# A change to a kernel

A Trainium2 kernel in Tile. Each change is traced through the code before it is run; then its result is given, and at the end why.

## The inputs

From the reference program:

~~~python
D_MODEL = 1024
BATCH = 1
SEQ = 2048
DEPTH = 1
DEC_BATCH = 8
DEC_SEQ = 16
PAST_LEN = 512
CHUNK = 64
D_MIX = 2 * D_MODEL
HEAD_DIM = 64
D_A = 3 * D_MIX // 8
H_A = D_A // HEAD_DIM
R_W = 64
R_A = 64
GN_EPS = 64e-5
D_B = 3 * D_MIX // 8
H_B = D_B // HEAD_DIM
N_GROUPS = 2
HPG = H_B // N_GROUPS
D_STATE = 128
CONV_W = 4
CONV_DIM = D_B + 2 * N_GROUPS * D_STATE
D_C = D_MIX - D_A - D_B
H_C = D_C // HEAD_DIM
SB_BLOCK = 128
W_SHIFT = 3 * D_A + R_W + R_A
O1 = W_SHIFT
O2 = O1 + D_A
O3 = O2 + D_B
O4 = O3 + CONV_DIM
O5 = O4 + H_B
O6 = O5 + D_C
O7 = O6 + D_C
O8 = O7 + D_C
N_IN = O8 + D_C
IN_SPLITS = (O1, O2, O3, O4, O5, O6, O7, O8)
kernel_name = 'hybrid_rwkv7_mamba2_stickbreaking_stream_step'
_first_inputs = setup_inputs
_narrow_inputs = setup_inputs
~~~

The reference program's inputs, by name, type and shape:

~~~text
x_prompt: float32 [1, 2048, 1024]
x_sample: float32 [8, 16, 1024]
state_rwkv: float32 [1, 8, 12, 64, 64]
state_rwkv_shift: float32 [1, 8, 1, 2432]
state_ssm: float32 [1, 8, 12, 64, 128]
state_conv: float32 [1, 8, 3, 1280]
cache_sb_k: float32 [1, 8, 8, 512, 64]
cache_sb_v: float32 [1, 8, 8, 512, 64]
norm_w: float32 [1, 1024]
w_in: float32 [1, 1024, 7308]
w_out: float32 [1, 2048, 1024]
rwkv_mu: float32 [1, 2432]
rwkv_w0: float32 [1, 768]
rwkv_w2: float32 [1, 64, 768]
rwkv_a0: float32 [1, 768]
rwkv_a2: float32 [1, 64, 768]
rwkv_k_k: float32 [1, 768]
rwkv_k_a: float32 [1, 768]
rwkv_r_k: float32 [1, 12, 64]
rwkv_ln_w: float32 [1, 768]
rwkv_ln_b: float32 [1, 768]
ssm_conv_w: float32 [1, 4, 1280]
ssm_conv_b: float32 [1, 1280]
ssm_dt_bias: float32 [1, 12]
ssm_A_log: float32 [1, 12]
ssm_D: float32 [1, 12]
ssm_norm_w: float32 [1, 768]
sb_q_norm_w: float32 [1, 64]
sb_k_norm_w: float32 [1, 64]
~~~

## The kernel

This version passes the check below. Parts that the changes do not touch are left out, as marked.

~~~python
import math
from contextlib import ExitStack
import concourse.bass as bass
import concourse.tile as tile
from concourse import mybir
F32 = mybir.dt.float32
F32R = mybir.dt.float32r
BF16 = mybir.dt.bfloat16
I32 = mybir.dt.int32
AF = mybir.ActivationFunctionType
ALU = mybir.AluOpType
AX = mybir.AxisListType
PSUM = bass.MemoryType.PSUM
DRAM = bass.MemoryType.DRAM
D = 1024
SEQ = 2048
# ... lines 17 to 28 left out
class Unit:
    def __init__(self, g, c0, n):
# ... lines 31 to 34 left out
        self.nch = n // 64
        self.tag = "s" if self.np == 0 else ""
class Group:
# ... lines 38 to 40 left out
        self.nt = self.n // 128
        self.tiles = [(128 * i, p0 + 128 * i if 128 * i < np_ else None) for i in range(self.nt)]
# ... lines 43 to 47 left out
    def segs(self, c0, n):
        r = []
        if c0 < self.np:
            r.append((c0, min(n, self.np - c0), self.tok(c0)))
        if c0 + n > self.np:
            a = max(c0, self.np)
            r.append((a, c0 + n - a, self.tok(a)))
        return r
GROUPS = [
    Group(0, 512, True, [320, 320], [256, 256, 128]),
    Group(512, 512, False, [512], [256, 256]),
    Group(1024, 512, False, [512], [256, 256]),
    Group(1536, 512, False, [512], [256, 256]),
]
UN = 256
# ... lines 63 to 68 stand in the diff
        self.report = None
        self.old = set()
    def engine(self, e, eng):
        plan = self
# ... lines 73 to 80 left out
    def take(self, e, nm, f, a, k):
        outs = [k[x] for x in ("out", "accum_out") if k.get(x) is not None]
        ins = [x for y, x in k.items() if y not in ("out", "accum_out") and hasattr(x, "tensor")]
        aps = [x for x in a if hasattr(x, "tensor")]
        if "out" not in k:
            outs.append(aps.pop(0))
        self.ops.append((e, nm, f, a, k, outs, ins + aps))
    def region(self, ap):
        pat, off = ap.ap, ap.offset
        dram = ap.space == DRAM
# ... lines 91 to 113 left out
    def cost(self, e, nm, a, k, outs, ins):
# ... lines 115 to 127 left out
        return (0.05 if any(x.space == PSUM for x in ins) else 0.093) + n / 1200 + 0.093 * small
# ... lines 129 to 132 left out
    def emit(self):
        self.on = False
        ops, N = self.ops, len(self.ops)
        self.ops = []
        preds = [set() for _ in range(N)]
        acc = {}
        rings, tiles, touched = {}, {}, {}
        written = set(o.name for op in ops for o in op[5])
        fresh = [[] for _ in range(N)]
        first, begins = {}, [set() for _ in range(N)]
        for i, (e, nm, f, a, k, outs, ins) in enumerate(ops):
            for w, aps in ((False, ins), (True, outs)):
                for ap in aps:
# ... lines 146 to 148 left out
                    if tag is not None and ap.space != DRAM:
                        if name not in tiles:
                            tiles[name] = (tag, t.tag_meta.bufs)
                            touched[name] = set()
                            if name not in self.old:
                                fresh[i].append(name)
                                first[name] = i
                        if first.get(name, i) != i:
                            begins[i].add(first[name])
                        touched[name].add(i)
# ... lines 159 to 164 stand in the diff
                        j, p0, p1, m, w2 = x
                        if (w or w2) and p0 < r[2] and r[1] < p1 and m & r[3] and j != i:
                            preds[i].add(j)
                            if w and r[1] <= p0 and p1 <= r[2] and m & ~r[3] == 0:
                                continue
                        keep.append(x)
                    keep.append((i, r[1], r[2], r[3], w))
                    acc[name] = keep
        begins = [b - p for b, p in zip(begins, preds)]
        cost = [self.cost(*op[:2], *op[3:]) for op in ops]
        succ = [[] for _ in range(N)]
        for i, ps in enumerate(preds):
            for j in ps:
                succ[j].append(i)
        soft = [[] for _ in range(N)]
        for i, ps in enumerate(begins):
            for j in ps:
                soft[j].append(i)
        eng = [op[0] for op in ops]
        load = [op[1] == "dma_start" for op in ops]
        lag = lambda j, i: self.OTHER["Y"] if load[j] else self.LAG[eng[j]].get(eng[i], self.OTHER[eng[j]])
        order = {}
        for i in range(N):
            for x in fresh[i]:
                order.setdefault(tiles[x][0], []).append(x)
        free, nexts, left = {}, {}, {x: len(s) for x, s in touched.items()}
        for tag, xs in order.items():
            n = max(b for t, b in tiles.values() if t == tag)
            held = sum(1 for x, (t, b) in tiles.items() if t == tag and x in self.old)
            free[tag] = [(0.0, None)] * (n - held)
            nexts[tag] = 0
        todo = [len(p) + len(b) for p, b in zip(preds, begins)]
        ready = [0.0] * N
        clock = dict.fromkeys("TSVGY", 0.0)
        hw = dmac = 0.0
        lists = {e: [] for e in "TSVGY"}
        for i in range(N):
            if not todo[i]:
# ... lines 203 to 208 stand in the diff
                c = clock[e]
                for i in l:
                    t = ready[i]
                    ok = True
                    for x in fresh[i]:
                        tag = tiles[x][0]
                        if order[tag][nexts[tag]] != x or not free[tag]:
                            ok = False
                            break
# ... lines 218 to 223 stand in the diff
                        best = kx
            assert best, "no instruction can go on"
            t, i = best
# ... lines 227 to 229 left out
            for x in fresh[i]:
                tag = tiles[x][0]
                _, old = free[tag].pop(0)
# ... lines 233 to 236 left out
            if load[i]:
                clock[e] = t + cost[i]
                n, run = self.dma(ops[i][5][0], ops[i][6][0])
                if e == "Y":
                    hw = max(hw, t) + 0.46
                dmac = max(dmac, (hw if e == "Y" else clock[e]) + 0.65) + max(0.055, n * (2 if run < 512 else 1) / 360e3)
                end[i] = dmac
# ... lines 244 to 249 stand in the diff
                    ready[j] = max(ready[j], end[i] + lag(i, j) if d else t)
                    if not todo[j]:
                        lists[eng[j]].append(j)
            for ap in {x.name for x in ops[i][5] + ops[i][6]}:
                if ap in left:
                    left[ap] -= 1
                    if not left[ap]:
                        tag = tiles[ap][0]
                        if tag in free:
                            free[tag].append((max(end[j] + self.OTHER["Y" if load[j] else eng[j]] for j in touched[ap]), ap))
                            free[tag].sort(key=lambda x: x[0])
        self.old |= set(tiles)
        if self.report:
            self.report(ops, preds, start, end, clock, cost)
        ins, prev = {}, {}
        for i in seq:
            e, nm, f, a, k = ops[i][:5]
# ... lines 267 to 279 left out
def _build(ctx, tc, nc, A, O):
    plan = Plan(tc)
    V, S, G, T, Y = (plan.engine(e, x) for e, x in zip("VSGTY", (nc.vector, nc.scalar, nc.gpsimd, nc.tensor, nc.sync)))
    cp = ctx.enter_context(tc.tile_pool(name="const", bufs=1))
    ph = ExitStack()
    cp1 = ph.enter_context(tc.tile_pool(name="const1", bufs=1))
# ... lines 286 to 298 stand in the diff
        return ap.bitcast(F32)
    def const(shape, name, dt=F32, pool=cp1):
        return pool.tile(shape, dt, name=name)
    ident = const([128, 128], "ident", pool=cp)
    G.memset(ident, 1.0)
    G.affine_select(out=ident, in_=ident, pattern=[[-1, 128]], compare_op=ALU.is_equal, fill=0.0,
                    base=0, channel_multiplier=1)
    identb = const([128, 128], "identb", BF16, cp)
    V.tensor_copy(identb, ident)
    def trn(out, in_):
        k = in_.shape[0]
        T.transpose(out, in_, ident[0:k, 0:k])
# ... lines 311 to 335 left out
    for h in range(2):
        o = 64 * h
        V.tensor_copy(gmP[o:o + 64, 64:128], tri[o:o + 64, o:o + 64])
        V.tensor_tensor(gmP[o:o + 64, 0:64], tri[o:o + 64, o:o + 64], ident[o:o + 64, o:o + 64], ALU.subtract)
# ... lines 340 to 378 left out
    trn(p[:, 0:128], vrow)
# ... lines 380 to 434 left out
    with stg as st:
# ... lines 436 to 440 left out
        trn(p[:, 0:128], a[:, 0, :])
        trn(p[:, 128:152], a[0:24, 1, :])
# ... lines 443 to 448 left out
        trn(p[:, 0:120], b[:, 0, :])
        trn(p[:, 120:240], b[:, 1, :])
        V.tensor_copy(cvS, p[:, 0:240])
    def small_rsqrt(ss, n, scale, eps, tag):
# ... lines 453 to 455 left out
        V.tensor_scalar(m, ss, scale, eps, ALU.mult, ALU.add)
# ... lines 457 to 462 left out
    def split(raw, hi, lo, eng_hi=None, eng_lo=None):
        (eng_hi or S.copy)(hi, raw)
# ... lines 465 to 470 left out
    def wsplit(raw, hi, lo, eng):
        S.copy(hi, raw)
        eng.tensor_tensor(lo, raw, f32(hi), ALU.subtract)
        return hi, lo
    def wload(cols):
        res = []
        for half in range(2):
# ... lines 478 to 480 left out
            res.append([x.rearrange("p (k c) -> p k c", c=128) for x in wsplit(raw, hi, lo, G)])
        return res
    def wload_n(spec):
        n = sum(c for _, c in spec)
        res = []
        for q in range(4):
# ... lines 487 to 493 left out
            res.append([x.rearrange("p (k c) -> p k c", c=n) for x in wsplit(raw, hi, lo, G)])
        return n, res
    def dense_t(h, w, c, n):
        hh, hl = h
        p = pd()
# ... lines 499 to 504 left out
    def dense_n(h, w, c):
        hh, hl = h
        n, ws = w
        p = pd()
# ... lines 509 to 514 left out
    def project_ab(t, nt, half, tiles, acc, xtile):
        n = 128 * nt
        cq = slice(512 * half, 512 * half + 512)
        ps = [acc() for _ in range(nt)]
        for k in range(12):
            if k % 2 == 0:
                raw, oh, ol = [x[:, 0:2 * n].rearrange("p (k t) -> p k t", k=2) for x in tiles()]
                Y.dma_start(raw, oT[k:k + 2, :, t:t + n].rearrange("k p t -> p k t"))
                S.copy(oh, raw)
# ... lines 524 to 566 left out
    def sb_piece(g, h, kind, j):
# ... lines 568 to 572 left out
        for b in range(0, g.nt, 2):
# ... lines 574 to 604 left out
            if kind != "v":
                dst = qS if kind == "q" else kS
# ... lines 607 to 668 left out
    def rwkv_pre(g, h, pool):
# ... lines 670 to 672 left out
        for u in g.pieces:
            n = u.n
            c = slice(u.c0, u.c0 + n)
# ... lines 676 to 704 left out
    def rwkv_prep(g, u, d, D, lo, pr, pool, NB, w2):
        n, np_, nch, ncp = u.n, u.np, u.nch, u.ncp
        ws, as_ = lo
        cu = slice(u.c0, u.c0 + n)
# ... lines 709 to 711 left out
        NT = 1 if g.s else 2
        def tmp(nm):
            return pool.tile([128, UN], F32, name=nm, tag=nm, bufs=NT)
        sq = tmp("sq")
        S.activation(sq[:, :n], k_s, AF.Square, scale=vc(V_KK + pr))
        p = pg()
        nw = n // 128
        for i in range(nw):
            mm(p[:, 2 * i:2 * i + 2], sq[:, 128 * i:128 * i + 128], sel)
# ... lines 721 to 724 left out
        S.copy(rb[:, 0:nw], r2[:, 0:2 * nw].rearrange("p (a h) -> p a h", h=2).unsqueeze(3).to_broadcast([128, nw, 2, 64]))
        p = pg()
        for i in range(nw):
            trn(p[:, 128 * i:128 * i + 128], rb[:, i].rearrange("p h a -> p (h a)"))
# ... lines 729 to 733 left out
        c = tmp("sq")
        S.activation(c[:, :n], p[:, :n], AF.Tanh, bias=vh(V_W0 + pr), scale=0.5)
        S.activation(c[:, :n], c[:, :n], AF.Identity, bias=1.0)
# ... lines 737 to 744 left out
        S.activation(a[:, :n], p[:, :n], AF.Tanh, bias=vh(V_A0 + pr), scale=0.5)
        EL = ELS = ELl = None
        if np_:
            EL = pool.tile([128, UN // 64, 65], F32, name="EL", tag="EL", bufs=NT)
            G.memset(EL[:, :, 0:1], 1.0)
            S.activation(EL[:, 0:ncp, 1:65], c[:, :np_].rearrange("p (c t) -> p c t", t=64), AF.Exp, scale=-KAPPA / 2)
            ELl = pool.tile([128, UN // 64], F32, name="ELl", tag="ELl", bufs=NB)
            G.tensor_copy(ELl[:, 0:ncp], EL[:, 0:ncp, 64])
        if u.s:
            ELS = pool.tile([128, 8, 17], F32, name="ELS", tag="ELS", bufs=1)
            G.memset(ELS[:, :, 0:1], 1.0)
            S.activation(ELS[:, :, 1:17], c[:, np_:n].rearrange("p (b t) -> p b t", t=16), AF.Exp, scale=-KAPPA / 2)
        EN = c
        S.activation(EN[:, :n], c[:, :n], AF.Exp, scale=KAPPA / 2)
        ba = tmp("ba")
        V.scalar_tensor_tensor(ba[:, :n], a[:, :n], 1.0, k_s, ALU.add, ALU.mult)
        S.activation(a[:, :n], a[:, :n], AF.Identity, bias=kahn[:, pr:pr + 1], scale=vh(V_KA + pr))
        km = a
        V.scalar_tensor_tensor(km[:, :n], a[:, :n], 1.0, k_s, ALU.add, ALU.mult)
        ST = pool.tile([128, nch, 2, 128], F32, name="ST", tag="ST" + u.tag, bufs=nb)
        BK = pool.tile([128, nch, 128], F32, name="BK", tag="BK", bufs=NT)
        for h in range(2):
            o = slice(64 * h, 64 * h + 64)
            nkk = kkn[o, pr:pr + 1]
            hkk = vech[o, V_KK + pr:V_KK + pr + 1]
            if np_:
                c3 = lambda x: x[o, :np_].rearrange("p (c t) -> p c t", t=64)
                V.scalar_tensor_tensor(ST[o, 0:ncp, h, 0:64], c3(q), nkk, EL[o, 0:ncp, 0:64], ALU.mult, ALU.mult)
                (G if h else V).tensor_tensor(ST[o, 0:ncp, h, 64:128], c3(r_s), EL[o, 0:ncp, 1:65], ALU.mult)
            if u.s:
                c4 = lambda x: x[o, np_:n].rearrange("p (c b t) -> p c b t", b=4, t=16)
                e4 = ELS[o].rearrange("p (c b) t -> p c b t", b=4)
                for c_ in range(2):
                    V.scalar_tensor_tensor(ST[o, ncp + c_, h, 0:64].rearrange("p (b t) -> p b t", t=16), c4(q)[:, c_],
                                           nkk, e4[:, c_, :, 0:16], ALU.mult, ALU.mult)
                    V.tensor_tensor(ST[o, ncp + c_, h, 64:128].rearrange("p (b t) -> p b t", t=16), c4(r_s)[:, c_],
                                    e4[:, c_, :, 1:17], ALU.mult)
# ... lines 782 to 785 left out
        GB = pool.tile([128, nch, 128], F32, name="GB", tag="GB" + u.tag, bufs=nb)
        mk = gmS if u.s else gmP
        m = nch
        p = [pg(), pg()]
        for c_ in range(m):
            for h in range(2):
                o = slice(64 * h, 64 * h + 64)
                mm(p[h][:, 128 * c_:128 * c_ + 128], BK[o, c_, :], ST[o, c_, h, :])
        for h in range(2):
            o, q_ = slice(64 * h, 64 * h + 64), slice(64 - 64 * h, 128 - 64 * h)
            p3 = p[h][:, 0:128 * m].rearrange("p (c t) -> p c t", t=128)
            mb = lambda x: mk[x].unsqueeze(1).to_broadcast([64, m, 128])
            V.tensor_tensor(GB[o, 0:m, :], p3[o], mb(o), ALU.mult)
            V.tensor_tensor(ST[q_, 0:m, h, :], p3[q_], mb(q_), ALU.mult)
        BKn = pool.tile([128, nch, 128], F32, name="BKn", tag="BKn" + u.tag, bufs=nb)
        RV = pool.tile([128, nch, 2, 64], F32, name="RV", tag="RV" + u.tag, bufs=nb)
        p = pg()
        for c_ in range(m):
            trn(p[:, 128 * c_:128 * c_ + 128], BK[:, c_, :])
        S.copy(BKn, p[:, 0:128 * m].rearrange("p (c k) -> p c k", k=128))
        for c0 in range(0, nch + 1, 4):
            m = min(4, nch + 1 - c0)
            p = pg()
            for c_ in range(m):
                trn(p[:, 128 * c_:128 * c_ + 128], v_f[:, 64 * (c0 + c_):64 * (c0 + c_) + 128])
            p3 = p[:, 0:128 * m].rearrange("p (c k) -> p c k", k=128)
            e = min(m, nch - c0)
            if e > 0:
                S.copy(RV[64:128, c0:c0 + e, 0, :], p3[64:128, 0:e, 0:64])
            f = 1 if c0 == 0 else 0
            S.copy(RV[0:64, c0 + f - 1:c0 + m - 1, 1, :], p3[0:64, f:m, 64:128])
# ... lines 817 to 822 left out
        d.update(EL=ELl, ELS=ELS, ST=ST, GB=GB, BKn=BKn, RV=RV, bo=bo)
    def rwkv_inv(g, uds, ix, pool):
        da, dd = dA[ix], dD[ix]
        c0, n = uds[0][0].c0 // 64, sum(u.nch for u, _ in uds)
        nb = 1 if g.s else 2
        for u, d in uds:
            Y.dma_start(chunk_view(da, u.c0 // 64, u.nch), d["GB"][:, 0:u.nch, 0:64])
# ... lines 830 to 844 left out
        for src, dst in ((DN, dd[0]), (DX, dd[1])):
            for i in range(4):
                Y.dma_start(diag_view(dst, c0, n, i), src[2 * n * i:2 * n * i + 2 * n])
        for u, d in uds:
            Dt = pool.tile([128, u.nch, 64], F32, name="Dt", tag="Dt" + u.tag, bufs=1 if u.tag else 2)
            Y.dma_start(Dt, chunk_view(dd[1], u.c0 // 64, u.nch))
# ... lines 851 to 853 left out
            Dn = pool.tile([128, u.nch, 64], F32, name="Dn", tag="Dn", bufs=2)
            Y.dma_start(Dn, chunk_view(dd[0], u.c0 // 64, u.nch))
            V.tensor_tensor(d["GB"][:, :, 0:64], d["GB"][:, :, 0:64],
                            offd.unsqueeze(1).to_broadcast([128, u.nch, 64]), ALU.mult)
            d.update(Dn=Dn, Dt=Dt)
    def rwkv_inv2(u, d, pool, NB):
        if u.s:
            return
        GB, Dn, Dt = d["GB"], d["Dn"], d["Dt"]
        nq = u.nch
        U = Dn
        p = pg()
        for c_ in range(nq):
            for h in range(2):
                o = slice(64 * h, 64 * h + 64)
                mm(p[o, 64 * c_:64 * c_ + 64], GB[o, c_, 0:64], Dn[o, c_, :])
        S.copy(U, p[:, 0:64 * nq].rearrange("p (c t) -> p c t", t=64))
        Tt = pool.tile([128, nq, 64], F32, name="Tt", tag="Tt", bufs=NB)
        R = Dt
        for k in range(3):
            p = pg()
            for c_ in range(nq):
                for h in range(2):
                    o = slice(64 * h, 64 * h + 64)
                    mm(p[o, 64 * c_:64 * c_ + 64], U[o, c_, :], R[o, c_, :])
            V.tensor_tensor(Tt, p[:, 0:64 * nq].rearrange("p (c t) -> p c t", t=64), Dt, ALU.add)
            R = Tt
# ... lines 881 to 887 stand in the diff
                G.tensor_copy(RV[hs[h], 0, h, :], Spp[hs[h], pr, :])
        Sn = None
        if u.s:
# ... lines 891 to 903 stand in the diff
                    G.memset(RV[hs[h], c_, h, :], 0.0)
                    for x in range(2):
                        for b in range(4):
                            t_ = slice(64 * x + 16 * b, 64 * x + 16 * b + 16)
                            G.tensor_copy(SM[hs[h], b, t_], ST[hs[h], c_, h, t_])
            for h in range(2):
                o = hs[h]
                mm(zp[o, 0:64], ST[:, c_, h, 0:64], RV[:, c_, h, :], True, not smp)
                if smp:
                    for b in range(4):
                        mm(zp[o, 0:64], SM[o, b, 0:64], S0T[o, 4 * cs + b, :], False, b == 3)
            Z = pool.tile([128, 64], F32, name="Z", tag="Z", bufs=3)
# ... lines 916 to 935 stand in the diff
                for h in range(2):
                    if c_ < u.ncp - 1:
# ... lines 938 to 947 stand in the diff
                    V.tensor_tensor(rvm, RV[:, c_, h, :].unsqueeze(1).to_broadcast([128, 4, 64]),
                                    rm4.unsqueeze(2).to_broadcast([128, 4, 64]), ALU.mult)
                    mm(up[hs[h], 0:256], BKn[:, c_, 64 * h:64 * h + 64], rvm.rearrange("p b v -> p (b v)"))
                sl = slice(4 * cs, 4 * cs + 4)
                u3 = up[:, 0:256].rearrange("p (b v) -> p b v", v=64)
# ... lines 953 to 981 stand in the diff
        G.tensor_tensor(o[:, :n], o[:, :n], gate[:, u.c0:u.c0 + n], ALU.mult)
        for c, k, t in g.segs(u.c0, n):
            Y.dma_start(oT[pr, :, t:t + k], o[:, c - u.c0:c - u.c0 + k])
    def rwkv_states_in(pr, pool):
        S0T = pool.tile([128, 8, 64], F32, name="S0T", tag="S0T", bufs=1)
        for q in range(2):
# ... lines 988 to 991 left out
            p = py()
            for b in range(4):
                trn(p[:, 64 * b:64 * b + 64], raw[:, b, :])
            S.copy(S0T[:, 4 * q:4 * q + 4, :], p[:, 0:256].rearrange("p (b v) -> p b v", v=64))
        return S0T
    def rwkv_states_out(pr, Sn, pool):
        for q in range(2):
            res = pool.tile([64, 4, 128], F32, name="s1r", tag="s0r", bufs=1)
            p = py()
            for b in range(4):
                trn(p[0:64, 128 * b:128 * b + 128], Sn[:, 4 * q + b, :])
            S.copy(res, p[0:64].rearrange("p (b k) -> p b k", k=128))
# ... lines 1004 to 1006 left out
    def stage_rwkv(g, h, pool, NB, fill):
        lo = rwkv_pre(g, h, pool)
        ds = [[dict() for _ in g.units] for pr in range(6)]
        Ds = [dict() for pr in range(6)]
        def dense(pr, nms):
            if pr < 6:
                rwkv_dense(g, h, pr, pool, nms, Ds[pr])
        us = [u for u in g.units if not u.s]
        smp = [(len(us), u) for u in g.units if u.s]
        todo = [(pr, k) for pr in range(6) for k in range(len(us))]
        w2 = {}
        def prep(i):
            if i < len(todo):
                pr, k = todo[i]
# ... lines 1021 to 1025 left out
                for u, d in uds:
                    rwkv_prep(g, u, d, Ds[pr], lo, pr, pool, NB, w2[pr])
                rwkv_inv(g, uds, pr % NSCR, pool)
        def inv2(i):
# ... lines 1030 to 1035 stand in the diff
            S0T = None
            if k == 0 and smp:
                S0T = rwkv_states_in(pr, pool)
                uds = [(u, ds[pr][j]) for j, u in smp] + uds
            for u, d in uds:
# ... lines 1041 to 1047 stand in the diff
        prep(0)
        prep(1)
        dense(1, "krv")
        prep(2)
        dense(0, "g")
        inv2(0)
        for i in range(len(todo)):
            pr, k = todo[i]
            inv2(i + 1)
            chain(i)
            if k == 0:
                prep(i + 3)
                dense(pr + 2, "kv")
            else:
# ... lines 1062 to 1067 stand in the diff
        nt = g.nt
        x = dtv[:, 0:nt, :]
        e = pool.tile([128, 5, 12], F32, name="dte", tag="dte", bufs=1)
        V.tensor_scalar(e[:, 0:nt], x, 80.0, None, ALU.min)
# ... lines 1072 to 1087 left out
        at = pool.tile([12, 640], F32, name="at", tag="at", bufs=1)
        for i0 in range(0, nt, 4):
            p = pg()
            m = min(4, nt - i0)
            for i in range(m):
                trn(p[0:12, 128 * i:128 * i + 128], acs[:, i0 + i, :])
# ... lines 1094 to 1097 left out
    def conv_block(g, u_, p, kb, pool, out):
# ... lines 1099 to 1103 left out
        S.copy(u[:, 3:3 + np_], p[:, 0:np_])
        S.activation(t[:, :n], p[:, :n], AF.Identity, bias=vh(V_CB + kb), scale=w(3))
# ... lines 1106 to 1108 left out
        if u_.s:
# ... lines 1110 to 1114 left out
            S.copy(u2[:, :, 3:19], p[:, np_:n].rearrange("p (b t) -> p b t", t=16))
# ... lines 1116 to 1118 left out
        s = pool.tile([128, g.pn], F32, name="cs", tag="cs", bufs=1 if g.s else 2)
        S.activation(s[:, :n], t[:, :n], AF.Tanh)
        V.scalar_tensor_tensor(out, s[:, :n], 1.0, t[:, :n], ALU.add, ALU.mult)
    def stage_ssd(g, h, pool):
        dt, acs, ex = ssd_dt(g, pool)
        ysb = pool.tile([128, g.nt, 768], F32, name="ysb", tag="ysb", bufs=1)
        for gr in range(2):
            xc = []
            for j in range(5):
# ... lines 1128 to 1133 left out
                xc.append(o)
# ... lines 1135 to 1144 left out
        for b in range(0, g.nt, 3):
# ... lines 1146 to 1158 left out
            for kb in range(6):
                p = pg()
                for i in range(nt):
                    trn(p[:, 128 * i:128 * i + 128], ysb[:, b + i, 128 * kb:128 * kb + 128])
                o = pool.tile([128, 384], F32, name="so", tag="so", bufs=2)
                S.activation(o[:, :128 * nt], p[:, :128 * nt], AF.Identity, scale=vh(V_SNW + kb))
# ... lines 1165 to 1167 left out
    def ssd_tile(g, gr, c, p0, ti, xc, dt, acs, ex, ysb, pool):
        smp = p0 is None
        cs = slice(c, c + 128)
        hg = slice(6 * gr, 6 * gr + 6)
# ... lines 1172 to 1175 left out
        for j in range(3):
            trn(p[:, 128 * j:128 * j + 128], xc[j][:, cs])
# ... lines 1178 to 1185 left out
        trn(p[:, 0:128], xc[3][:, cs])
        Bn = pool.tile([128, 128], F32, name="Bn", tag="Bn", bufs=2)
        S.copy(Bn, p[:, 0:128])
        mm(p[:, 128:256], xc[3][:, cs], xc[4][:, cs])
# ... lines 1190 to 1194 left out
        for h in range(6):
            S.activation(M[:, h, :], ab[:, h, :], AF.Relu, bias=acs[:, ti, 6 * gr + h:6 * gr + h + 1], scale=-1.0)
        S.activation(M, M, AF.Exp, scale=-1.0)
        V.tensor_tensor(M, M, sc.unsqueeze(1).to_broadcast([128, 6, 128]), ALU.mult)
        yd = pz()
        for h in range(6):
            mm(yd[:, 64 * h:64 * h + 64], M[:, h, :], xdt[:, 64 * h:64 * h + 64])
        yf = py()
        if not smp:
# ... lines 1204 to 1210 stand in the diff
        else:
            CM = pool.tile([128, 8, 128], F32, name="CM", tag="CM", bufs=1)
            G.memset(CM, 0.0)
            for b in range(NS):
# ... lines 1215 to 1217 left out
            for b in range(NS):
# ... lines 1219 to 1221 left out
                for a in range(3):
                    trn(p[:, 128 * a:128 * a + 128], raw[:, a, :])
                s0 = pool.tile([128, 384], F32, name="s0T", tag="s0T", bufs=2)
                S.copy(s0, p[:, 0:384])
# ... lines 1226 to 1232 stand in the diff
                p = pg()
                for a in range(3):
                    trn(p[:, 128 * a:128 * a + 128], s0[:, 128 * a:128 * a + 128])
                s1 = pool.tile([128, 3, 128], F32, name="s1", tag="s1", bufs=1)
                S.copy(s1, p[:, 0:384].rearrange("p (a n) -> p a n", n=128))
# ... lines 1238 to 1258 left out
    plan.on = True
    h = stage_h(GROUPS[0], hp)
    sb_piece(GROUPS[0], h, "q", 0)
    for gi, g in enumerate(GROUPS):
        ng = GROUPS[gi + 1] if gi + 1 < len(GROUPS) else None
        with tc.tile_pool(name=f"m{gi}", bufs=2) as pool:
# ... lines 1265 to 1272 left out
        def project(*a):
            return lambda: project_ab(*a, lambda: wtile(512), pd, lambda: tw(512))
# ... lines 1275 to 1280 left out
        else:
            for i, a in enumerate(proj_parts(GROUPS[gi - 1])):
                fill.setdefault(2 * min(i, 5), []).append(project(*a))
            if ng:
                for j in range(4):
                    fill.setdefault(2 * j + 1, []).append(gate(j))
            else:
                for j in range(4):
                    fill.setdefault(9 + j // 2 * 2, []).append(gate(j))
        if ng:
            fill.setdefault(9, []).append(following)
            fill[11] = pieces(ng, nh, "q0") + (pieces(ng, nh, "q1 k0 k1 v0 v1"))
        with tc.tile_pool(name=f"r{gi}", bufs=2) as pool:
# ... lines 1294 to 1297 left out
    with tc.tile_pool(name="fin", bufs=1) as pool:
        r = pool.tile([64, 6, 128], F32, name="r")
        for q in range(2):
            p = pg()
            for i in range(3):
                trn(p[0:64, 128 * i:128 * i + 128], Spp[:, 3 * q + i, :])
# ... lines 1304 to 1308 left out
        for q in range(2):
            p = pg()
            for i in range(3):
                a = 3 * q + i
                trn(p[:, 128 * i:128 * i + 128], sf[:, 128 * a:128 * a + 128])
# ... lines 1314 to 1317 left out
        trn(p[0:19, 0:128], carU)
        trn(p[0:30, 128:256], carC.rearrange("p k i -> p (k i)"))
# ... lines 1320 to 1326 left out
        trn(p[:, 0:128], outU[:, 0:128])
        trn(p[0:24, 128:256], outU[:, 128:152])
        trn(p[0:120, 256:384], outC[:, 0:120])
        trn(p[0:120, 384:512], outC[:, 120:240])
# ... lines 1331 to 1340 left out
    pp = ctx.enter_context(tc.tile_pool(name="psum2", bufs=1, space=PSUM))
    def psum2(tag, bufs):
        return lambda: pp.tile([128, 512], F32, name=tag, tag=tag, bufs=bufs)
# ... lines 1344 to 1354 left out
    def att_sample(b, pool, QS, KS, oS):
# ... lines 1356 to 1363 left out
        for pr in range(4):
            p = pt()
            for i in range(4):
                trn(p[:, 128 * i:128 * i + 128], kc[:, i, 2 * pr:2 * pr + 2, :].rearrange("p h d -> p (h d)"))
            S.copy(kT[:, pr, 0:512], p)
# ... lines 1369 to 1375 left out
        for pr in range(4):
# ... lines 1377 to 1381 left out
        I = pool.tile([128, 529], F32, name="IS")
        for o_, z_, m in ((0, z, 512), (512, zn, 16)):
            S.activation(sg[:, o_:o_ + m], z_[:, 0:m], AF.Sigmoid, scale=0.125)
            S.activation(ke[:, o_:o_ + m], z_[:, 0:m], AF.Sigmoid, scale=-0.125)
# ... lines 1386 to 1390 left out
        for i in range(4):
            trn(p[:, 128 * i:128 * i + 128], sg[:, 128 * i:128 * i + 128])
        trn(p2[0:16, 0:128], sg[:, 512:528])
        aT = pool.tile([128, 5, 128], F32, name="aTS")
        S.copy(aT[:, 0:4, :], p.rearrange("p (i q) -> p i q", q=128))
        V.tensor_copy(aT[0:16, 4, :], p2[0:16, 0:128])
        o = ot_()
        for h in range(8):
            oo = o[64 * (h % 2):64 * (h % 2) + 64, 16 * (h // 2):16 * (h // 2) + 16]
            for i in range(4):
                mm(oo, vc_[:, i, h, :], aT[:, i, 16 * h:16 * h + 16], i == 0, False)
            mm(oo, vn[:, 64 * h:64 * h + 64], aT[0:16, 4, 16 * h:16 * h + 16], False, True)
        V.tensor_copy(oS[:, :, 16 * b:16 * b + 16], o[:, 0:64].rearrange("p (a q) -> p a q", q=16))
    def gated(o, j, t, n, oh, ol):
# ... lines 1405 to 1409 left out
        S.copy(oh, o)
        V.tensor_tensor(ol, o, f32(oh), ALU.subtract)
    def att_head(h, q0, oc):
        pr, par = h // 2, h % 2
        nk = q0 // 512 + 1
        ro = slice(64 * par, 64 * par + 64)
# ... lines 1416 to 1428 left out
        for sub in range(2):
# ... lines 1430 to 1432 left out
            for j in range(nk - 1, -1, -1):
# ... lines 1434 to 1438 left out
                for t in range(2):
                    m = 128 * (2 * sub + t + 1) if diag else 512
                    qs = slice(128 * (2 * sub + t), 128 * (2 * sub + t) + 128)
# ... lines 1442 to 1448 left out
                    I = kp.tile([128, 513], F32, name="I", tag="I", bufs=4)
                    S.activation(ke[:, 0:m], z[:, 0:m], AF.Sigmoid, scale=-0.125)
                    S.activation(sg[:, 0:m], z[:, 0:m], AF.Sigmoid, scale=0.125)
# ... lines 1452 to 1478 left out
    def project_c(t, n, oh, ol):
        for i in range(n // 128):
            tk = slice(t + 128 * i, t + 128 * i + 128)
            dst = O["y_p"][0, tk] if t < SEQ else O["y_s"].rearrange("b t d -> (b t) d")
# ... lines 1483 to 1515 left out
    plan.on = True
    with tc.tile_pool(name="rest", bufs=1) as pool:
        tiles = lambda: [pool.tile([128, 512], F32 if nm == "pr" else F32R, name=nm, tag=nm, bufs=4)
                         for nm in ("pr", "ph", "pl")]
        xtile = lambda: pool.tile([128, 512], F32, name="px", tag="px", bufs=2)
        todo = proj_parts(GROUPS[-1])
# ... lines 1522 to 1524 left out
        before = att_stage(0, None, fill)
        plan.emit()
        plan.on = True
    with tc.tile_pool(name="attS", bufs=1) as pool:
        smp = sample_load(pool)
        before = att_stage(512, before, lambda h: att_sample(h, pool, *smp))
# ... lines 1531 to 1534 left out
        before = att_stage(1024, before, lambda h: project_c(SEQ, 128, oh, ol) if h == 0 else None)
        plan.emit()
        plan.on = True
    before = att_stage(1536, before, lambda h: None)
# ... lines 1539 to 1549 left out
def kernel(**inputs):
# ... lines 1551 to 1561 left out
    for name, shape in _OUTS:
        O[name] = nc.dram_tensor(f"out_{name}", shape, F32, kind="ExternalOutput").ap()
# ... lines 1564 to 1567 left out
~~~

## The check

Each version is built for the chip and then run in the instruction-level simulator with its race detector on. The run must end, and the outputs must be finite and agree with the reference within bounds. A version can fail by a data race, a semaphore race, a deadlock, NaN or inf, wrong values, a read of memory that it has not written, or a refusal by the build. The simulator fills memory that was never written with NaN and refuses most reads of bytes that still belong to an earlier tile. Tile gives a tile its slot at its first write; tiles of one tag take their slots in the order in which the code first writes them, while other ready work may be reordered; a deadlock over slots is found when the kernel is built.

## Change 1, to the kernel above

~~~diff
--- before.py
+++ after.py
@@ -63,6 +63,7 @@
 class Plan:
     LAG = {"T": {"T": 0.11}, "S": {"S": 0.143, "T": 0.283, "V": 0.131, "G": 0.159}, "V": {"V": 0.127, "T": 0.233, "G": 0.155},
            "G": {"G": 0.11, "S": 0.488, "T": 0.151, "V": 0.074}, "Y": {}}
+    BANK = (1 << 512) - 1
     OTHER = {"T": 0.197, "S": 0.12, "V": 0.128, "G": 0.07, "Y": 0.91}
     def __init__(self, tc):
         self.tc, self.on, self.ops, self.masks = tc, False, [], {}
@@ -159,6 +160,8 @@
                     if name not in written:
                         continue
                     r = self.region(ap)
+                    if w and k.get("start"):
+                        r = r[0], r[1] // 32 * 32, -(-r[2] // 32) * 32, self.BANK
                     l = acc.setdefault(name, [])
                     keep = []
                     for x in l:
@@ -203,6 +206,8 @@
                 lists[eng[i]].append(i)
         end, start, last, seq = [0.0] * N, [0.0] * N, {}, []
         after = {}
+        banks = [{x.name for x in op[5] + op[6] if x.space == PSUM} for op in ops]
+        bank = {}
         while len(seq) < N:
             best = None
             for e, l in lists.items():
@@ -218,6 +223,10 @@
                         t = max(t, free[tag][0][0])
                     if not ok:
                         continue
+                    for x in banks[i]:
+                        for e2, y in bank.get(x, {}).items():
+                            if e2 != e:
+                                t = max(t, y)
                     t = max(t, c)
                     kx = (t, i)
                     if best is None or kx < best:
@@ -244,6 +253,8 @@
             else:
                 clock[e] = end[i] = t + cost[i]
             seq.append(i)
+            for x in banks[i]:
+                bank.setdefault(x, {})[e] = end[i] + self.OTHER[e]
             for l, d in ((succ[i], True), (soft[i], False)):
                 for j in l:
                     todo[j] -= 1
@@ -286,13 +297,15 @@
     pp = ph.enter_context(tc.tile_pool(name="psum", bufs=2, space=PSUM))
     dr = ctx.enter_context(tc.tile_pool(name="scratch", bufs=1, space=DRAM))
     def pd(cols=512):
-        return pp.tile([128, 512], F32, name="pd", tag="pd", bufs=2)
+        return pp.tile([128, 512], F32, name="pd", tag="pd", bufs=3)
     def pg():
         return pp.tile([128, 512], F32, name="pg", tag="pg", bufs=2)
     def pz():
-        return pp.tile([128, 512], F32, name="pz", tag="pz", bufs=2)
+        return pp.tile([128, 512], F32, name="pz", tag="pz", bufs=1)
+    def pu():
+        return pp.tile([128, 512], F32, name="pu", tag="pu", bufs=1)
     def py():
-        return pp.tile([128, 512], F32, name="py", tag="py", bufs=2)
+        return pp.tile([128, 512], F32, name="py", tag="py", bufs=1)
     def mm(out, lhsT, rhs, start=True, stop=True):
         T.matmul(out, lhsT, rhs, start=start, stop=stop, skip_group_check=True)
     def f32(ap):
@@ -881,7 +894,7 @@
         d["T"] = Tt
     def rwkv_chain(u, d, pr, pool, S0T, prv, nxt):
         ST, GB, BKn, RV, EL, ELS, Tt = (d[x] for x in ("ST", "GB", "BKn", "RV", "EL", "ELS", "T"))
-        Ysb = pool.tile([128, UN // 128, 128], F32, name="Ysb", tag="Ysb", bufs=2)
+        Ysb = pool.tile([128, UN // 64, 64], F32, name="Ysb", tag="Ysb", bufs=2)
         hs = (slice(0, 64), slice(64, 128))
         if u.np and prv is None:
             for h in range(2):
@@ -891,13 +904,11 @@
             Sn = S0T
             SM = pool.tile([128, 4, 128], F32, name="SM", tag="s0r", bufs=1)
             G.memset(SM, 0.0)
-        yp = None
+        yp = py()
         for c_ in range(u.nch):
             smp = c_ >= u.ncp
             cs = c_ - u.ncp
-            if c_ % 2 == 0:
-                yp = [py(), py()]
-            yo = slice(64 * (c_ % 2), 64 * (c_ % 2) + 64)
+            yc = slice(64 * c_, 64 * c_ + 64)
             zp = pz()
             if smp:
                 for h in range(2):
@@ -916,20 +927,18 @@
             S.copy(Z, zp[:, 0:64])
             for h in range(2):
                 o = hs[h]
-                yc = yp[h][yo, 0:64]
-                mm(yc, ST[:, c_, h, 64:128], RV[:, c_, h, :], True, False)
+                mm(yp[o, yc], ST[:, c_, h, 64:128], RV[:, c_, h, :], True, False)
                 if smp:
                     for b in range(4):
-                        mm(yc, SM[o, b, 64:128], S0T[o, 4 * cs + b, :], False, False)
-            up = pz()
+                        mm(yp[o, yc], SM[o, b, 64:128], S0T[o, 4 * cs + b, :], False, False)
+            up = pu()
             if not smp:
                 for h in range(2):
                     mm(up[hs[h], 0:64], ident[hs[h], hs[h]], RV[hs[h], c_, h, :], True, False)
-            ap = pz()
             for h in range(2):
-                mm(ap[hs[h], 0:64], Tt[hs[h], c_, :], Z[hs[h], :])
-            S.copy(RV[hs[0], c_, 0, :], ap[hs[0], 0:64])
-            V.tensor_copy(RV[hs[1], c_, 1, :], ap[hs[1], 0:64])
+                mm(zp[hs[h], 64:128], Tt[hs[h], c_, :], Z[hs[h], :])
+            for h in range(2):
+                S.copy(RV[hs[h], c_, h, :], zp[hs[h], 64:128])
             if not smp:
                 for h in range(2):
                     mm(up[hs[h], 0:64], BKn[:, c_, 64 * h:64 * h + 64], RV[:, c_, h, :], False, True)
@@ -938,10 +947,7 @@
                         dst = RV[hs[h], c_ + 1, h, :]
                     else:
                         dst = nxt["RV"][hs[h], 0, h, :] if nxt else Spp[hs[h], pr, :]
-                    if h:
-                        V.tensor_scalar(dst, up[hs[h], 0:64], EL[hs[h], c_:c_ + 1], None, ALU.mult)
-                    else:
-                        S.activation(dst, up[hs[h], 0:64], AF.Identity, scale=EL[hs[h], c_:c_ + 1])
+                    V.tensor_scalar(dst, up[hs[h], 0:64], EL[hs[h], c_:c_ + 1], None, ALU.mult)
             else:
                 for h in range(2):
                     rvm = tw(256).rearrange("p (b v) -> p b v", v=64)
@@ -953,29 +959,27 @@
                 V.tensor_tensor(Sn[:, sl, :], u3, S0T[:, sl, :], ALU.add)
                 V.tensor_tensor(Sn[:, sl, :], Sn[:, sl, :], ELS[:, sl, 16:17].to_broadcast([128, 4, 64]), ALU.mult)
             for h in range(2):
-                mm(yp[h][yo, 0:64], GB[hs[h], c_, 64:128], RV[hs[h], c_, h, :], False, True)
-            if c_ % 2 == 1:
-                for h in range(2):
-                    S.copy(Ysb[:, c_ // 2, 64 * h:64 * h + 64], yp[h][:, 0:64])
+                mm(yp[hs[h], yc], GB[hs[h], c_, 64:128], RV[hs[h], c_, h, :], False, True)
+        S.copy(Ysb[:, 0:u.nch, :], yp[:, 0:u.n].rearrange("p (c v) -> p c v", v=64))
         return Ysb, Sn
     def rwkv_out(g, u, d, gate, pr, Ysb, pool):
-        n, nt = u.n, u.n // 128
-        y3 = Ysb[:, 0:nt, :].rearrange("p t (h v) -> p (t h) v", v=64)
-        m = 2 * nt
+        n, m = u.n, u.nch
+        y3 = Ysb[:, 0:m, :]
         mean = sp.tile([128, 6], F32, name="gmean", tag="gmean")
         V.reduce_sum(mean[:, 0:m], y3, axis=AX.X)
         V.tensor_scalar(mean[:, 0:m], mean[:, 0:m], 1.0 / 64, None, ALU.mult)
         V.tensor_tensor(y3, y3, mean[:, 0:m].unsqueeze(2).to_broadcast([128, m, 64]), ALU.subtract)
-        sq = pool.tile([128, UN // 128, 128], F32, name="ysq", tag="oo", bufs=1 if g.s else 2)
-        s3 = sq[:, 0:nt, :].rearrange("p t (h v) -> p (t h) v", v=64)
+        sq = pool.tile([128, UN], F32, name="ysq", tag="oo", bufs=1 if g.s else 2)
+        s3 = sq[:, 0:n].rearrange("p (c v) -> p c v", v=64)
         G.tensor_tensor(s3, y3, y3, ALU.mult)
         var = sp.tile([128, 6], F32, name="gvar", tag="gvar")
         V.reduce_sum(var[:, 0:m], s3, axis=AX.X)
         rs = small_rsqrt(var[:, 0:m], m, 1.0 / 64, 64e-5, "g")
         V.tensor_tensor(y3, y3, rs.unsqueeze(2).to_broadcast([128, m, 64]), ALU.mult)
         p = py()
-        for i in range(nt):
-            trn(p[:, 128 * i:128 * i + 128], Ysb[:, i, :])
+        for c_ in range(m):
+            for o in (slice(0, 64), slice(64, 128)):
+                mm(p[o, 64 * c_:64 * c_ + 64], Ysb[o, c_, :], ident[o, o])
         o = pool.tile([128, UN], F32, name="oo", tag="oo", bufs=1 if g.s else 2)
         S.activation(o[:, :n], p[:, :n], AF.Identity, bias=vh(V_LNB + pr), scale=vh(V_LNW + pr))
         G.tensor_tensor(o[:, :n], o[:, :n], d["bo"], ALU.add)
@@ -1030,6 +1034,10 @@
             if i < len(todo):
                 pr, k = todo[i]
                 rwkv_inv2(us[k], ds[pr][k], pool, NB)
+        done = []
+        def out():
+            if done:
+                done.pop()()
         def chain(i):
             pr, k = todo[i]
             uds = [(us[k], ds[pr][k])]
@@ -1041,7 +1049,8 @@
                 prv = ds[pr][k - 1] if k and not u.s else None
                 nxt = ds[pr][k + 1] if k + 1 < len(us) and not u.s else None
                 y, Sn = rwkv_chain(u, d, pr, pool, S0T, prv, nxt)
-                rwkv_out(g, u, d, Ds[pr]["g"], pr, y, pool)
+                out()
+                done.append(lambda u=u, d=d, y=y: rwkv_out(g, u, d, Ds[pr]["g"], pr, y, pool))
                 if u.s:
                     rwkv_states_out(pr, Sn, pool)
         dense(0, "krv")
@@ -1062,6 +1071,8 @@
                 dense(pr + 2, "r")
                 prep(i + 3)
                 dense(pr + 1, "g")
+            if i + 1 == len(todo):
+                out()
             for f in fill.get(i, ()):
                 f()
     def ssd_dt(g, pool):
@@ -1204,7 +1215,7 @@
             mm(yf[:, 0:384], xc[4][:, cs], Ssm[:, hg, :].rearrange("p h v -> p (h v)"))
             cd = sp.tile([128, 6], F32, name="cd", tag="cd")
             S.activation(cd, ab[:, :, 127], AF.Exp)
-            up = pz()
+            up = pu()
             mm(up[:, 0:384], Bn, xe)
             V.tensor_tensor(Ssm[:, hg, :], Ssm[:, hg, :], bc(cd), ALU.mult)
             V.tensor_tensor(Ssm[:, hg, :], Ssm[:, hg, :], hv(up[:, 0:384]), ALU.add)
@@ -1226,7 +1237,7 @@
                 mm(yf[:, 0:384], CM[:, b, :], s0, b == 0, b == 7)
                 xm = pool.tile([128, 384], F32, name="xm", tag="xm", bufs=1)
                 V.tensor_scalar(xm, xe, rm8[:, b:b + 1], None, ALU.mult)
-                up = pz()
+                up = pu()
                 mm(up[:, 0:384], Bn, xm)
                 V.tensor_tensor(hv(s0), hv(s0), bc(cd[:, :, b]), ALU.mult)
                 V.tensor_tensor(s0, s0, up[:, 0:384], ALU.add)
~~~

### Trace

1. The hunks, in order.
- `Plan.BANK`: a mask of 512 bits.
- `emit`: a write with `start` set is widened to whole quadrants and to `BANK` when `preds` is built.
- `banks`, `bank` (three hunks): start-time estimates for instructions on one PSUM tile.
- PSUM tags: `pd` 2 to 3, `pz` 2 to 1, new `pu` 1, `py` 2 to 1.
- `rwkv_chain`: `Ysb` becomes [128, 4, 64]; one `yp` per unit, head on partitions, chunk on columns; `up` from `pu`; `ap` becomes `zp[:, 64:128]`; both `RV` copies on ScalarE, both state scalings on VectorE; one copy into `Ysb`.
- `rwkv_out`: new views; transposes become 64×64 matmuls against `ident[o, o]`.
- `stage_rwkv`: `rwkv_out` deferred by one chain through `done`.
- `ssd_tile`: `up` from `pu`, twice.

2. Banks. 3 + 2 + 1 + 1 + 1 = 8 tiles of [128, 512] fp32, 2 KiB per partition each: all eight banks, no more. `Ysb` stays 1 KiB per slot and `sq` 1 KiB.

3. Slots, run by hand. Does a tag with one slot hold two live tiles?
- `pz`: chunk 0's `zp` is last read by the `RV` copies; chunk 1's `zp` matmul reads `RV[:, 1, h, :]`, written from `up` after those copies. No cycle.
- `pu`: `up` of chunk c is last read by the scaling into `RV[c+1]`, before `up` of c+1.
- `py`, group 0, k = 0: `rwkv_states_in` (two tiles, each copied out at once), `yp` of the sample unit, `p` of the earlier `rwkv_out`, `rwkv_states_out`, `yp` of the prompt unit, `p` of the sample `rwkv_out`. Each is read out before the next is written.
- `Ysb`, 2 slots: chain n writes one, `out()` then consumes chain n−1's. Two live.
- `g` tile: `dense(pr + 1, "g")` is now written after chain(pr, 1) and before `rwkv_out(pr, 1)` reads `Ds[pr]["g"]`. `d["bo"]` also lives one chain longer. Both allocations are left out.
- `ssd_tile`: `yd` holds the only `pz`, `yf` the only `py`, `up` now has `pu`. Whether the left-out lines 1172 to 1190 take further `pz` or `py` tiles is not printed.
- The lambda binds `u`, `d`, `y` by default; `pr` is a local of that `chain` call, so it keeps its value. The last `out()` runs at `i + 1 == len(todo)`.

4. Values of the new layout. `yp[o, yc]` gets `ST[:, c_, h, 64:128]` as stationary: 64 tokens on partitions 64h to 64h+63, 64 values on columns 64c to 64c+63. `Ysb[(h,t), c, v]` is reduced over v, which is the norm per head and token; m = `u.nch` ≤ 4 fits `[128, 6]`. `mm(p[o, 64c:64c+64], Ysb[o, c_, :], ident[o, o])` gives out[v, t], partitions (h, v), columns 64c + t: the layout that `V_LNB`, `bo` and `gate` expect. All n columns are written on both halves before the read.

5. Written-bits. In `yp`, chunk c+1's `start=True` clears the whole bank on its quadrants. If it ran before chunk c's closing `GB` matmul, that matmul would overwrite. The widened region makes chunk c's closing write a predecessor in `preds`, and the Trainium skill ("TensorE: Matmul & The Clock Gate") states that matmuls start and end in program order. The widening acts only through `k.get("start")`; `mm` passes `start=start` as a keyword, so it applies. Whether lines 267 to 279 pin the order of `seq` is left out. The two heads use quadrants 0-1 and 2-3 and stay independent. In `zp`, the `Tt` matmul clears bits after the group has closed, since it reads `Z`, the copy of the finished group; data in columns 0 to 63 is untouched. The values hold.

6. Engines on one bank. `zp` is now read only by ScalarE, `up` only by VectorE. The `Tt` matmul writes `zp` after `S.copy(Z, ...)` through `Z`. `S.copy(RV[hs[0]...])` reads partitions 0-63 while the h = 1 matmul writes 64-127: different quadrants. Each is a two-engine pair inside one tile, which Tile orders.

7. TensorE against TensorE from different row tiles. The Trainium skill ("PSUM — Partial Sum Buffer") states that different row tiles may not access one bank at the same time, that software must synchronise them, and that the collision was measured on one bank × quadrant. Queue order alone does not separate them.
- Diagonal pairs: `zp[hs[h], 64:128]` and the new `p[o, ...]` matmuls use row tile 0 into quadrants 0-1 and row tile 64 into quadrants 2-3 of one bank. The quadrants differ, and within `zp` and the new `p` a given quadrant is only ever written by one row tile or by a full-height matmul. `rwkv_inv2` and the old `ap` pass the race detector with exactly this pair, which shows that the detector counts by quadrant.
- `yp` before the change: `yp[h][yo]` put row tile 64h into either partition half, so each head needed its own bank. After it: `mm(yp[hs[h], yc], GB[hs[h], c_, 64:128], RV[hs[h], c_, h, :])` has rows and output both on `hs[h]`; so has `mm(yp[o, yc], SM[o, b, 64:128], S0T[o, ...])`. Quadrants 0-1 see K = 128 matmuls and row tile 0; quadrants 2-3 see K = 128 matmuls and row tile 64.
- Does a K = 128 start overlap a K = 64 write on the same quadrant? Chunk c's closing matmul (rows 64-127, h = 1) is followed by chunk c+1's full-height start. The two share array rows. The unchanged `zp` and `up` groups mix the same two heights on the same partitions. Within one `zp`, `up`, `yp` or new `p` tile, no pair of disjoint row tiles meets on one quadrant.

8. Reads before writes. The single `S.copy(Ysb[:, 0:u.nch, :], yp[:, 0:u.n]...)` reads columns 0 to n−1, all written by chunks 0 to nch−1 on both halves (n = 256: four chunks; n = 128: two). `y3` reads only `0:m`. `RV[hs[h], c_, h, :]` reads `zp[hs[h], 64:128]`, written by the matmul just above. `rwkv_chain` of the next unit does not rewrite the earlier `Ysb`.

9. Legality. The new matmuls are fp32, and those with K = 64 have M = 64 and start partitions 0 or 64 equal on both operands and output. `V.tensor_scalar` has one PSUM input and an SBUF pointer scalar on the same partitions. GpSimd gains no PSUM operand. `banks` uses `x.name` and `x.space`, both used elsewhere in `emit`; it shifts the estimates, and with them the order of `seq`, but cannot block the choice, since `ok` is unaffected.

10. Weighing. No printed line gives a certain fault. The possible ones rest on left-out allocations: first a slot cycle on `g` or `bo` from the deferred `rwkv_out`, or on `py`/`pz` at one slot, which would show at build as a deadlock or the `no instruction can go on` assertion; second a same-bank row-tile report on `yp`. The riskiest new access is the `start=True` write into `yp[o, yc]` beside the previous chunk's open group, closed by `r = r[0], r[1] // 32 * 32, -(-r[2] // 32) * 32, self.BANK`. The forecast is a pass, with the slot counts as the main doubt.

Verdict before the run: it passes the check (chance of passing: 62 in 100).

### Result

The version passed the check.

## Why change 1 passed

A near version failed with a data race:

~~~text
PsumBankConflict: PSUM bank conflict (core 0): PE WRITE(py_3448) and the earlier PE WRITE(py_3448) both use PSUM bank 7, partitions 0-31, and nothing orders them: the earlier instruction is PE instruction #1788 and engine PE is only synchronized with PE instructions through #1773. PSUM collision: two Tensor Engine matmuls from different row tiles (stationary operands at SBUF partitions 0 and 64, tiling mode 64x64) write the same PSUM bank quadrant (partitions 0-63 and 0-63) without ordering. The PE array runs different row tiles of one tiling mode concurrently; on trn2 this is NRT error 1004 (PSUM_COLLISION) at 4 or more fp32 columns per matmul and silently wrong sums at 1-2 columns.
[cut]
~~~

From that version to this one (the hunks that bear on the fault; 12 others are left out):

~~~diff
--- before.py
+++ after.py
@@ -895,11 +905,9 @@
             SM = pool.tile([128, 4, 128], F32, name="SM", tag="s0r", bufs=1)
             G.memset(SM, 0.0)
-        yp = None
+        yp = py()
         for c_ in range(u.nch):
             smp = c_ >= u.ncp
             cs = c_ - u.ncp
-            if c_ % 2 == 0:
-                yp = py()
-            yo = slice(64 * (c_ % 2), 64 * (c_ % 2) + 64)
+            yc = slice(64 * c_, 64 * c_ + 64)
             zp = pz()
             if smp:
@@ -920,18 +928,16 @@
             for h in range(2):
                 o = hs[h]
-                yc = yp[yo, 64 * h:64 * h + 64]
-                mm(yc, ST[:, c_, h, 64:128], RV[:, c_, h, :], h == 0, False)
+                mm(yp[o, yc], ST[:, c_, h, 64:128], RV[:, c_, h, :], True, False)
                 if smp:
                     for b in range(4):
-                        mm(yc, SM[o, b, 64:128], S0T[o, 4 * cs + b, :], False, False)
-            up = pz()
+                        mm(yp[o, yc], SM[o, b, 64:128], S0T[o, 4 * cs + b, :], False, False)
+            up = pu()
             if not smp:
                 for h in range(2):
                     mm(up[hs[h], 0:64], ident[hs[h], hs[h]], RV[hs[h], c_, h, :], True, False)
-            ap = pz()
             for h in range(2):
-                mm(ap[hs[h], 0:64], Tt[hs[h], c_, :], Z[hs[h], :])
-            S.copy(RV[hs[0], c_, 0, :], ap[hs[0], 0:64])
-            V.tensor_copy(RV[hs[1], c_, 1, :], ap[hs[1], 0:64])
+                mm(zp[hs[h], 64:128], Tt[hs[h], c_, :], Z[hs[h], :])
+            for h in range(2):
+                S.copy(RV[hs[h], c_, h, :], zp[hs[h], 64:128])
             if not smp:
                 for h in range(2):
@@ -957,18 +960,16 @@
                 V.tensor_tensor(Sn[:, sl, :], Sn[:, sl, :], ELS[:, sl, 16:17].to_broadcast([128, 4, 64]), ALU.mult)
             for h in range(2):
-                mm(yp[yo, 64 * h:64 * h + 64], GB[hs[h], c_, 64:128], RV[hs[h], c_, h, :], False, True)
-            if c_ % 2 == 1:
-                S.copy(Ysb[:, c_ // 2, :], yp[:, 0:128])
+                mm(yp[hs[h], yc], GB[hs[h], c_, 64:128], RV[hs[h], c_, h, :], False, True)
+        S.copy(Ysb[:, 0:u.nch, :], yp[:, 0:u.n].rearrange("p (c v) -> p c v", v=64))
         return Ysb, Sn
     def rwkv_out(g, u, d, gate, pr, Ysb, pool):
-        n, nt = u.n, u.n // 128
-        y3 = Ysb[:, 0:nt, :].rearrange("p t (h v) -> p (t h) v", v=64)
-        m = 2 * nt
+        n, m = u.n, u.nch
+        y3 = Ysb[:, 0:m, :]
         mean = sp.tile([128, 6], F32, name="gmean", tag="gmean")
         V.reduce_sum(mean[:, 0:m], y3, axis=AX.X)
         V.tensor_scalar(mean[:, 0:m], mean[:, 0:m], 1.0 / 64, None, ALU.mult)
         V.tensor_tensor(y3, y3, mean[:, 0:m].unsqueeze(2).to_broadcast([128, m, 64]), ALU.subtract)
-        sq = pool.tile([128, UN // 128, 128], F32, name="ysq", tag="oo", bufs=1 if g.s else 2)
-        s3 = sq[:, 0:nt, :].rearrange("p t (h v) -> p (t h) v", v=64)
+        sq = pool.tile([128, UN], F32, name="ysq", tag="oo", bufs=1 if g.s else 2)
+        s3 = sq[:, 0:n].rearrange("p (c v) -> p c v", v=64)
         G.tensor_tensor(s3, y3, y3, ALU.mult)
         var = sp.tile([128, 6], F32, name="gvar", tag="gvar")
~~~

The weakest place is `yp`, where both heads now share one `py` bank. The deciding rule is stated by the Trainium skill ("PSUM — Partial Sum Buffer") and by the message alike: matmuls from different row tiles of one tiling mode may not write one bank × quadrant without ordering. The near version put the chunk on partitions and the head on columns: `mm(yp[yo, 64 * h:64 * h + 64], GB[hs[h], c_, 64:128], RV[hs[h], c_, h, :], False, True)`. For even `c_`, `yo` is 0:64. Both h = 0 (stationary at partition 0) and h = 1 (stationary at partition 64) are 64x64 matmuls into partitions 0-63 of one tile. That matches the message: `py_3448`, stationary operands at 0 and 64, partitions 0-63 and 0-63. The message does not name the pair. It is likely these closing `GB` matmuls or the `SM[o, b, 64:128]` ones, which were placed the same way.

This version writes `mm(yp[hs[h], yc], GB[hs[h], c_, 64:128], ...)` and `mm(yp[o, yc], SM[o, ...], ...)`. In these matmuls row tile 0 reaches only partitions 0-63 and row tile 64 only 64-127. The new `mm(p[o, ...], Ysb[o, c_, :], ident[o, o])` does the same. The original kernel was protected by `yp = [py(), py()]`, one bank per head. The skill quotes AWS's rule per bank but measured it per bank × quadrant. On a chip, this layout is not run.

The trace in hindsight. Step 7 decided it: it saw that `yp[h][yo]` needed a bank per head and that rows and output now both lie on `hs[h]`. Step 3 rested on left-out allocations (`g`, `bo`, the `ssd_tile` lines). Step 5 rested on left-out emission lines. The pass settles both for this build and run: no slot deadlock, and the values are right. Step 7 inferred quadrant counting from passing code, and the message confirms it. Step 7's claim that full-height and 64-row matmuls do not collide rested on their shared array rows and on the `zp` and `up` groups, which mix the same two heights in the kernel that passed; the pass bears it out for this run. The message speaks only of row tiles "of one tiling mode". Step 10 named the written-bits as the riskiest access, but the near version broke on the row-tile pair, which it ranked second.

To carry over. When two heads' K = 64 matmuls are merged into one PSUM tile, list each matmul's stationary start partition against its output partitions. No bank quadrant may receive unordered writes from both row tile 0 and row tile 64 of one tiling mode.
